# Double-buffered weight grid in the spread phase, stored in eight 64-token spans

A Trainium2 kernel in raw Bass, reviewed for correctness before it was run.

## The reference

~~~python
import math
import jax, jax.numpy as jnp
from jax import lax
import numpy as np
D_MODEL = 1024
BATCH = 1
SEQ = 512
DEPTH = 1
N_META = 16
CHUNK = 64
RET_HEADS = 4
RET_DK = 256
RET_DV = 512
RET_QK = RET_HEADS * RET_DK
RET_V = RET_HEADS * RET_DV
ROPE_BASE = 10000.0
DN_HEADS = 8
DN_DK = 128
DN_DV = 128
DN_QK = DN_HEADS * DN_DK
DN_V = DN_HEADS * DN_DV
CONV_WIDTH = 5
DN_CONV_CH = 2 * DN_QK + DN_V
PEER_HEADS = 8
PEER_NKEYS = 128
PEER_DQ = 256
PEER_TOPK = 16
N_EXPERTS = PEER_NKEYS * PEER_NKEYS
IN_WIDTH = 2 * RET_QK + 2 * RET_V + 2 * DN_QK + 2 * DN_V + 4 * DN_HEADS + 2 * D_MODEL
DEEPNORM_ALPHA = (2.0 * DEPTH) ** 0.25
DEEPNORM_BETA = (8.0 * DEPTH) ** -0.25
LN_EPS = 1e-5
RMS_EPS = 1e-6
kernel_name = "hybrid_retention_gdn_peer_encoder"
def layer_norm(x, g=None, b=None):
    xf = x.astype(jnp.float32)
    mu = jnp.mean(xf, -1, keepdims=True)
    var = jnp.mean(jnp.square(xf - mu), -1, keepdims=True)
    y = (xf - mu) * lax.rsqrt(var + LN_EPS)
    if g is not None:
        y = y * g.astype(jnp.float32) + b.astype(jnp.float32)
    return y.astype(x.dtype)
def rms_norm(x, g):
    xf = x.astype(jnp.float32)
    y = xf * lax.rsqrt(jnp.mean(jnp.square(xf), -1, keepdims=True) + RMS_EPS)
    return (y * g.astype(jnp.float32)).astype(x.dtype)
def l2norm(x):
    xf = x.astype(jnp.float32)
    return (xf * lax.rsqrt(jnp.sum(jnp.square(xf), -1, keepdims=True) + RMS_EPS)).astype(x.dtype)
def rotary(x, pos):
    d = x.shape[-1]
    inv = 1.0 / (ROPE_BASE ** (jnp.arange(0, d, 2, dtype=jnp.float32) / d))
    ang = pos.astype(jnp.float32)[:, None] * inv[None, :]
    cos = jnp.cos(ang)[None, :, None, :]
    sin = jnp.sin(ang)[None, :, None, :]
    x1, x2 = jnp.split(x.astype(jnp.float32), 2, axis=-1)
    return jnp.concatenate([x1 * cos - x2 * sin, x1 * sin + x2 * cos], -1).astype(x.dtype)
def depthwise_conv(x, w):
    W = w.shape[0]
    return lax.conv_general_dilated(
        x, w[:, None, :].astype(x.dtype), (1,), [((W - 1) // 2, W // 2)],
        dimension_numbers=('NWC', 'WIO', 'NWC'), feature_group_count=x.shape[-1])
def to_chunks(t, front):
    B, L = t.shape[:2]
    pad = (-L) % CHUNK
    widths = [(0, 0), (pad, 0) if front else (0, pad)] + [(0, 0)] * (t.ndim - 2)
    t = jnp.pad(t, widths)
    n = (L + pad) // CHUNK
    t = t.reshape((B, n, CHUNK) + t.shape[2:])
    return t.transpose((1, 0, 3, 2) + tuple(range(4, t.ndim)))
def from_chunks(o, L, front):
    N, B, H, C, d = o.shape
    o = o.transpose(1, 0, 3, 2, 4).reshape(B, N * C, H, d)
    pad = N * C - L
    return o[:, pad:] if front else o[:, :L]
def chunked_retention(q, k, v, logdec, strict):
    C = q.shape[-2]
    b = jnp.cumsum(logdec, axis=-1)
    mask = jnp.tril(jnp.ones((C, C), bool), -1 if strict else 0)
    diff = b[..., :, None] - b[..., None, :]
    dmat = jnp.where(mask, jnp.exp(jnp.where(mask, diff, 0.0)), 0.0)
    scores = jnp.einsum('nbhid,nbhjd->nbhij', q, k) * dmat
    o_intra = jnp.einsum('nbhij,nbhjv->nbhiv', scores, v)
    q_dec = q * jnp.exp(b)[..., None]
    k_dec = k * jnp.exp(b[..., -1:] - b)[..., None]
    chunk_dec = jnp.exp(b[..., -1])
    def step(S, inp):
        qd, kd, vc, cd = inp
        o = jnp.einsum('bhid,bhdv->bhiv', qd, S)
        S = S * cd[..., None, None] + jnp.einsum('bhjd,bhjv->bhdv', kd, vc)
        return S, o
    S0 = jnp.zeros(q.shape[1:3] + (q.shape[-1], v.shape[-1]), q.dtype)
    _, o_inter = lax.scan(step, S0, (q_dec, k_dec, v, chunk_dec))
    return o_intra + o_inter
def chunked_gated_delta(q, k, v, g, beta):
    C = q.shape[-2]
    dv = v.shape[-1]
    b = jnp.cumsum(g, axis=-1)
    incl = jnp.tril(jnp.ones((C, C), bool), 0)
    strict = jnp.tril(jnp.ones((C, C), bool), -1)
    diff = b[..., :, None] - b[..., None, :]
    dec = jnp.where(incl, jnp.exp(jnp.where(incl, diff, 0.0)), 0.0)
    k_beta = k * beta[..., None]
    A = jnp.where(strict, jnp.einsum('nbhid,nbhjd->nbhij', k_beta, k) * dec, 0.0)
    lhs = A + jnp.eye(C, dtype=A.dtype)
    rhs = jnp.concatenate([v * beta[..., None], k_beta * jnp.exp(b)[..., None]], -1)
    sol = lax.linalg.triangular_solve(lhs.astype(jnp.float32), rhs.astype(jnp.float32),
                                      left_side=True, lower=True, unit_diagonal=True).astype(q.dtype)
    u, w = sol[..., :dv], sol[..., dv:]
    attn = jnp.einsum('nbhid,nbhjd->nbhij', q, k) * dec
    q_dec = q * jnp.exp(b)[..., None]
    k_dec = k * jnp.exp(b[..., -1:] - b)[..., None]
    chunk_dec = jnp.exp(b[..., -1])
    def step(S, inp):
        qd, kd, ac, uc, wc, cd = inp
        v_new = uc - jnp.einsum('bhid,bhdv->bhiv', wc, S)
        o = jnp.einsum('bhid,bhdv->bhiv', qd, S) + jnp.einsum('bhij,bhjv->bhiv', ac, v_new)
        S = S * cd[..., None, None] + jnp.einsum('bhjd,bhjv->bhdv', kd, v_new)
        return S, o
    S0 = jnp.zeros(q.shape[1:3] + (q.shape[-1], dv), q.dtype)
    _, o = lax.scan(step, S0, (q_dec, k_dec, attn, u, w, chunk_dec))
    return o
def retention_branch(q, k, v, gate, pos, decay_logit):
    B, L, _ = q.shape
    q = rotary(q.reshape(B, L, RET_HEADS, RET_DK), pos)
    k = rotary(k.reshape(B, L, RET_HEADS, RET_DK), pos) * (RET_DK ** -0.5)
    v = v.reshape(B, L, RET_HEADS, RET_DV)
    logdec = jax.nn.log_sigmoid(decay_logit.astype(jnp.float32)).astype(q.dtype)
    out = jnp.zeros_like(v)
    for d in range(2):
        bwd = d == 1
        seq = (lambda t: jnp.flip(t, 1)) if bwd else (lambda t: t)
        ld = jnp.broadcast_to(logdec[d], (B, L, RET_HEADS))
        o = chunked_retention(to_chunks(seq(q), not bwd), to_chunks(seq(k), not bwd),
                              to_chunks(seq(v), not bwd), to_chunks(ld, not bwd), strict=bwd)
        out = out + seq(from_chunks(o, L, not bwd))
    o = layer_norm(out).reshape(B, L, RET_V)
    return o * jax.nn.silu(gate)
def deltanet_branch(q, k, v, z, a, bgate, conv_w, a_log, dt_bias, norm_g):
    B, L, _ = q.shape
    qkv = jax.nn.silu(depthwise_conv(jnp.concatenate([q, k, v], -1), conv_w))
    q, k, v = jnp.split(qkv, [DN_QK, 2 * DN_QK], axis=-1)
    q = l2norm(q.reshape(B, L, DN_HEADS, DN_DK)) * (DN_DK ** -0.5)
    k = l2norm(k.reshape(B, L, DN_HEADS, DN_DK))
    v = v.reshape(B, L, DN_HEADS, DN_DV)
    a = a.reshape(B, L, 2, DN_HEADS)
    bgate = bgate.reshape(B, L, 2, DN_HEADS)
    g = -jnp.exp(a_log) * jax.nn.softplus(a + dt_bias)
    beta = jax.nn.sigmoid(bgate)
    out = jnp.zeros_like(v)
    for d in range(2):
        bwd = d == 1
        seq = (lambda t: jnp.flip(t, 1)) if bwd else (lambda t: t)
        o = chunked_gated_delta(to_chunks(seq(q), not bwd), to_chunks(seq(k), not bwd),
                                to_chunks(seq(v), not bwd), to_chunks(seq(g[:, :, d]), not bwd),
                                to_chunks(seq(beta[:, :, d]), not bwd))
        out = out + seq(from_chunks(o, L, not bwd))
    o = rms_norm(out, norm_g).reshape(B, L, DN_V)
    return o * jax.nn.silu(z)
def hybrid_mixer(h, pos, w_in, ret_decay_logit, dn_conv, dn_a_log, dn_dt_bias, dn_norm_g, p_ret, p_dn, w_out):
    sizes = [RET_QK, RET_QK, RET_V, RET_V, DN_QK, DN_QK, DN_V, DN_V,
             2 * DN_HEADS, 2 * DN_HEADS, D_MODEL, D_MODEL]
    points = [int(s) for s in np.cumsum(sizes)[:-1]]
    proj = h @ w_in
    (rq, rk, rv, rg, dq, dk, dv, dz, da, db, gate_a, gate_b) = jnp.split(proj, points, axis=-1)
    y_ret = retention_branch(rq, rk, rv, rg, pos, ret_decay_logit)
    y_dn = deltanet_branch(dq, dk, dv, dz, da, db, dn_conv, dn_a_log, dn_dt_bias, dn_norm_g)
    merged = jax.nn.sigmoid(gate_a) * (y_ret @ p_ret) + jax.nn.sigmoid(gate_b) * (y_dn @ p_dn)
    return merged @ w_out
def peer_ffn(x, w_q, sub_keys, u_tab, v_tab):
    B, L, _ = x.shape
    K = PEER_TOPK
    q = (x @ w_q).reshape(B, L, PEER_HEADS, 2, PEER_DQ // 2)
    s = jnp.einsum('blhpd,hpnd->blhpn', q, sub_keys)
    s_top, i_top = lax.top_k(s, K)
    cand = (s_top[..., 0, :, None] + s_top[..., 1, None, :]).reshape(B, L, PEER_HEADS, K * K)
    best, flat = lax.top_k(cand, K)
    i1 = jnp.take_along_axis(i_top[..., 0, :], flat // K, axis=-1)
    i2 = jnp.take_along_axis(i_top[..., 1, :], flat % K, axis=-1)
    expert = i1 * PEER_NKEYS + i2
    gate = jax.nn.softmax(best.astype(jnp.float32), axis=-1).astype(x.dtype)
    def per_batch(args):
        xb, eb, gb = args
        def per_head(hargs):
            e, g = hargs
            act = jax.nn.gelu(jnp.einsum('ld,lkd->lk', xb, u_tab[e]), approximate=False)
            return jnp.einsum('lk,lkd->ld', act * g, v_tab[e])
        return jnp.sum(lax.map(per_head, (eb.transpose(1, 0, 2), gb.transpose(1, 0, 2))), axis=0)
    return lax.map(per_batch, (x, expert, gate))
def setup_inputs(seed: int = 0) -> dict:
    key = jax.random.key(seed)
    ks = jax.random.split(key, 24)
    f32 = jnp.float32
    def nrm(k, shape, scale):
        return jax.random.normal(k, shape, f32) * scale
    x = nrm(ks[0], (BATCH, SEQ, D_MODEL), 1.0)
    meta_tokens = nrm(ks[1], (N_META, D_MODEL), 1.0)
    emb_ln_g = 1.0 + nrm(ks[2], (D_MODEL,), 0.02)
    emb_ln_b = nrm(ks[3], (D_MODEL,), 0.02)
    w_in = nrm(ks[4], (DEPTH, D_MODEL, IN_WIDTH), D_MODEL ** -0.5)
    gam = 1.0 - 2.0 ** (-5.0 - jnp.arange(RET_HEADS, dtype=f32))
    ret_decay_logit = (jnp.log(gam) - jnp.log1p(-gam))[None, None, :] + nrm(ks[5], (DEPTH, 2, RET_HEADS), 0.05)
    dn_conv = nrm(ks[6], (DEPTH, CONV_WIDTH, DN_CONV_CH), CONV_WIDTH ** -0.5)
    dn_a_log = jnp.log(jax.random.uniform(ks[7], (DEPTH, 2, DN_HEADS), f32, 1.0, 16.0))
    dt = jnp.exp(jax.random.uniform(ks[8], (DEPTH, 2, DN_HEADS), f32, math.log(1e-3), math.log(1e-1)))
    dn_dt_bias = dt + jnp.log(-jnp.expm1(-dt))
    dn_norm_g = 1.0 + nrm(ks[9], (DEPTH, DN_DV), 0.02)
    p_ret = nrm(ks[10], (DEPTH, RET_V, D_MODEL), RET_V ** -0.5)
    p_dn = nrm(ks[11], (DEPTH, DN_V, D_MODEL), DN_V ** -0.5)
    w_out = nrm(ks[12], (DEPTH, D_MODEL, D_MODEL), DEEPNORM_BETA * D_MODEL ** -0.5)
    ln1_g = 1.0 + nrm(ks[13], (DEPTH, D_MODEL), 0.02)
    ln1_b = nrm(ks[14], (DEPTH, D_MODEL), 0.02)
    peer_wq = nrm(ks[15], (DEPTH, D_MODEL, PEER_HEADS * PEER_DQ), D_MODEL ** -0.5)
    peer_keys = nrm(ks[16], (DEPTH, PEER_HEADS, 2, PEER_NKEYS, PEER_DQ // 2), (PEER_DQ // 2) ** -0.5)
    peer_u = nrm(ks[17], (DEPTH, N_EXPERTS, D_MODEL), D_MODEL ** -0.5)
    peer_v = nrm(ks[18], (DEPTH, N_EXPERTS, D_MODEL), DEEPNORM_BETA)
    ln2_g = 1.0 + nrm(ks[19], (DEPTH, D_MODEL), 0.02)
    ln2_b = nrm(ks[20], (DEPTH, D_MODEL), 0.02)
    return {"x": x, "meta_tokens": meta_tokens, "emb_ln_g": emb_ln_g, "emb_ln_b": emb_ln_b,
            "w_in": w_in, "ret_decay_logit": ret_decay_logit, "dn_conv": dn_conv,
            "dn_a_log": dn_a_log, "dn_dt_bias": dn_dt_bias, "dn_norm_g": dn_norm_g,
            "p_ret": p_ret, "p_dn": p_dn, "w_out": w_out, "ln1_g": ln1_g, "ln1_b": ln1_b,
            "peer_wq": peer_wq, "peer_keys": peer_keys, "peer_u": peer_u, "peer_v": peer_v,
            "ln2_g": ln2_g, "ln2_b": ln2_b}
def reference(x, meta_tokens, emb_ln_g, emb_ln_b, w_in, ret_decay_logit, dn_conv, dn_a_log, dn_dt_bias,
              dn_norm_g, p_ret, p_dn, w_out, ln1_g, ln1_b, peer_wq, peer_keys, peer_u, peer_v, ln2_g, ln2_b):
    B = x.shape[0]
    meta = jnp.broadcast_to(meta_tokens[None].astype(x.dtype), (B, N_META, D_MODEL))
    h = layer_norm(jnp.concatenate([meta, x], axis=1), emb_ln_g, emb_ln_b)
    pos = jnp.arange(h.shape[1])
    for l in range(DEPTH):
        y = hybrid_mixer(h, pos, w_in[l], ret_decay_logit[l], dn_conv[l], dn_a_log[l], dn_dt_bias[l],
                         dn_norm_g[l], p_ret[l], p_dn[l], w_out[l])
        h = layer_norm(DEEPNORM_ALPHA * h + y, ln1_g[l], ln1_b[l])
        y = peer_ffn(h, peer_wq[l], peer_keys[l], peer_u[l], peer_v[l])
        h = layer_norm(DEEPNORM_ALPHA * h + y, ln2_g[l], ln2_b[l])
    return h[:, N_META:]
_drawn_inputs = setup_inputs
def setup_inputs(seed=0):
    import zlib
    import numpy as np
    out = dict(_drawn_inputs(seed))
    spreads = {}
    factors = {'dn_norm_g': 3.391, 'ln2_g': 2.836, 'ln2_b': 2.95}
    for name, (base, spread) in spreads.items():
        noise = np.random.default_rng([zlib.crc32(name.encode()), seed]).standard_normal(out[name].shape)
        drawn = base * np.exp(spread * noise) if base else spread * noise
        out[name] = __import__('jax').numpy.asarray(drawn.astype(out[name].dtype))
    for name, factor in factors.items():
        out[name] = (out[name] * factor).astype(out[name].dtype)
    return out
~~~

## The kernel before

This version passed the check below.

Parts that the change does not touch are left out, as marked.

~~~python
from contextlib import ExitStack
import numpy as np
import concourse.bass as bass
from concourse import mybir
from concourse.alu_op_type import AluOpType as ALU
ACT = mybir.ActivationFunctionType
AX = mybir.AxisListType
F32 = mybir.dt.float32
BF16 = mybir.dt.bfloat16
U32 = mybir.dt.uint32
P = 128
D = 1024
KC = D // P
SEQ = 512
META = 16
TOK = SEQ + META
NT = SEQ // P
RH, RDK, RDV = 4, 256, 512
DH, DK = 8, 128
CW = 5
PH, NK, TOPK = 8, 128, 16
ALPHA = 2.0 ** 0.25
LN_EPS, RMS_EPS = 1e-5, 1e-6
STRIP = SEQ + (NT - 1) * P + META
LEVELS = 7
# ... lines 26 to 29 left out
class Banks:
# ... lines 31 to 39 left out
    def bank(self, name):
        return self.place[name][0]
    def count(self, name, turn, done):
        b, k = self.place[name]
        return turn * self.uses[b] + (self.base[b] + k + (1 if done else 0))
    def wait_free(self, eng, name, turn=0):
        eng.wait_ge(self.free[self.bank(name)], self.count(name, turn, False))
    def wait_full(self, eng, name, turn=0):
        eng.wait_ge(self.full[self.bank(name)], self.count(name, turn, True))
    def wait_used(self, eng, name, turn=0):
        eng.wait_ge(self.full[self.bank(name)], self.count(name, turn, False))
    def wait_read(self, eng, name, turn=0):
        eng.wait_ge(self.free[self.bank(name)], self.count(name, turn, True))
    def fills(self, name, ins):
        ins.then_inc(self.full[self.bank(name)], 1)
    def reads(self, name, ins):
        ins.then_inc(self.free[self.bank(name)], 1)
class Chain:
    def __init__(self, eng, sem, base=0, turn=0, per_turn=0):
        self.eng, self.sem, self.base, self.turn, self.per_turn, self.n = eng, sem, base, turn, per_turn, 0
    def __call__(self, ins):
        ins.then_inc(self.sem, 1)
        self.n += 1
        self.eng.wait_ge(self.sem, self.turn * self.per_turn + (self.base + self.n))
    def ends_turn(self):
        assert self.n == self.per_turn, self.n
class Core:
    def __init__(self, nc, ctx):
        self.nc, self.ctx = nc, ctx
        self.banks = [ctx.enter_context(nc.psum_tensor(f"bank{b}", [P, 512], F32)) for b in range(8)]
# ... lines 70 to 72 left out
    def sem(self, name):
        return self.ctx.enter_context(self.nc.semaphore(name))
def sbuf(nc, ctx, name, shape, dtype=F32):
    return ctx.enter_context(nc.sbuf_tensor(name, shape, dtype))
# ... lines 77 to 82 left out
def embed(core, a, h0, hT, ident):
    nc = core.nc
    with ExitStack() as ctx:
# ... lines 86 to 98 left out
        with nc.Block() as block:
# ... lines 100 to 127 left out
            def _(act):
# ... lines 129 to 131 left out
                for t in range(NT + 1):
                    n = rows(t)
                    for h in range(2):
# ... lines 135 to 138 left out
                        nc.scalar.activation(hT[:, 4 * h:4 * h + 4, tok_cols(t)], src,
                                             ACT.Copy).then_inc(bk.free[b], 1)
            @block.tensor
            def _(pe):
# ... lines 143 to 424 left out
DIRS = ("f", "b")
def delta_net(core, a, hT, yT, ident):
    nc = core.nc
    NC5 = NT + 1
    with ExitStack() as ctx:
# ... lines 430 to 443 left out
        NEGB, BETA, NEGEXP, BETAEND, END, G = range(6)
# ... lines 445 to 513 left out
        with nc.Block() as block:
# ... lines 515 to 698 left out
            def _(act):
# ... lines 700 to 711 left out
                with act.Fori(0, DH) as h:
                    for i, name in enumerate("qkv"):
                        bk.wait_full(act, name, h)
                        bk.reads(name, nc.scalar.activation(pre[:, i, 2 + META:2 + TOK], out(name)[:, :],
                                                            ACT.Copy))
                    bk.wait_full(act, "pm", h)
                    bk.reads("pm", nc.scalar.activation(
                        pre[:, :, 2:2 + META], out("pm")[:, 0:3 * META].rearrange("p (i n) -> p i n", i=3),
                        ACT.Copy))
                    bk.wait_full(act, "z", h)
                    bk.reads("z", nc.scalar.activation(gz[:, :, :], by_chunk(out("z")[:, :]), ACT.Silu))
# ... lines 723 to 738 left out
                    act.wait_ge(s["sq_ready"], 2 * h + 2)
                    for name, i, c0, n in (("nq", 0, META, SEQ), ("nk", 1, META, SEQ), ("nm", 1, 0, META)):
                        bk.wait_full(act, name, h)
                        bk.reads(name, nc.scalar.activation(sq[:, i, c0:c0 + n], out(name)[:, 0:n], ACT.Sqrt,
                                                            bias=eps[:, i:i + 1],
                                                            scale=float(DK) if i == 0 else 1.0))
                    for name, dst in (("tv", v_tok), ("tk", k_tok)):
                        bk.wait_full(act, name, h)
                        bk.reads(name, nc.scalar.activation(dst[:, 0:NT, :], by_chunk(out(name)[:, :]),
                                                            ACT.Copy))
                    bk.wait_full(act, "tm", h)
                    nc.scalar.activation(v_tok[0:META, NT, :], out("tm")[0:META, 0:P], ACT.Copy)
                    bk.reads("tm", nc.scalar.activation(k_tok[0:META, NT, :], out("tm")[0:META, P:2 * P],
                                                        ACT.Copy))
                    for level in range(LEVELS):
                        parts = [("f", 0), ("b", 1)] + ([("m", 2)] if level < 4 else [])
                        if level:
                            for d, i in parts:
                                bk.wait_full(act, f"y{d}{level}", h)
                                if d == "m":
                                    ins = nc.scalar.activation(xm[0:META, 2, 0:META], out("ym1")[0:META, 0:META], ACT.Copy)
                                else:
                                    ins = nc.scalar.activation(yy[:, i, :, :], by_chunk(out(f"y{d}{level}")[:, :]),
                                                               ACT.Copy)
                                bk.reads(f"y{d}{level}", ins)
                        if level < LEVELS - 1:
                            for d, i in parts:
# ... lines 766 to 768 left out
                                if d == "m":
                                    ins = nc.scalar.activation(xm[0:META, 0, 0:META], out("ym1")[0:META, 0:META], ACT.Copy)
                                else:
                                    ins = nc.scalar.activation(x[:, i, :, :], by_chunk(out(f"x{d}{level}")[:, :]),
                                                               ACT.Copy)
                                bk.reads(f"x{d}{level}", ins)
                    for d, c in (step for steps in scan for step in steps if step[0] == "b"):
                        bk.wait_full(act, f"w{d}{c}", h)
                        nc.scalar.activation(vn[:, 1, :], out(f"w{d}{c}")[:, 0:DK], ACT.Copy,
                                             scale=sc(BETA, c, d))
                        bk.reads(f"w{d}{c}", nc.scalar.activation(v2[:, 1, :], out(f"w{d}{c}")[:, 0:DK],
                                                                  ACT.Copy, scale=sc(BETAEND, c, d)))
                    bk.wait_full(act, "o", h)
                    nc.scalar.activation(ysq[:, :, :], by_chunk(out("o")[:, :]), ACT.Square)\
# ... lines 783 to 786 left out
                    bk.reads("ty", nc.scalar.activation(yT[:, bass.ds(h, 1), :].rearrange("p o n -> p (o n)"),
                                                        out("ty")[:, :], ACT.Copy))
            @block.gpsimd
            def _(pool):
# ... lines 791 to 814 left out
            def _(dve):
# ... lines 816 to 825 left out
                nc.vector.tensor_copy(raw[:, 0:NT, :],
                                      core.banks[0][:, 0:NT * 32].rearrange("p (t n) -> p t n", t=NT))
                setup_bank.reads("ab", nc.vector.tensor_copy(raw[0:META, NT, :],
                                                             core.banks[0][0:META, NT * 32:NC5 * 32]))
                setup_bank.wait_read(dve, "ab")
                dve.wait_ge(s["tables_in"], 16 * 7)
# ... lines 832 to 843 left out
                dve.wait_ge(s["g_ready"], 1)
                sums = core.banks[1]
                running = ((scal[:, :, 0:NT, 0:8], sums[:, 0:32].rearrange("p (c n) -> p c n", c=NT),
                            sums[:, 128:192].rearrange("p (c n) -> p c n", c=NT)[:, :, 0:8]),
# ... lines 848 to 862 left out
                with dve.Fori(0, DH) as h:
# ... lines 864 to 939 left out
                    for steps in scan:
# ... lines 941 to 954 left out
                        for d, c in steps:
                            if c != final[d]:
                                i, name = DIRS.index(d), f"s{d}{c}"
                                bk.wait_full(dve, name, h)
# ... lines 959 to 980 left out
def mixer_out(core, a, h0, merged, h1T, ident):
    nc = core.nc
    with ExitStack() as ctx:
        w = sbuf(nc, ctx, "mix_w", [P, 2, KC, 512])
        mT = sbuf(nc, ctx, "mix_T", [P, KC, SEQ])
        gain = sbuf(nc, ctx, "mix_gain", [P, D])
        bias = sbuf(nc, ctx, "mix_bias", [P, D])
# ... lines 988 to 996 left out
        def out(name):
            return core.banks[bk.bank(name)]
        def transposed(pe, kind, src, t):
            for h in range(2):
# ... lines 1001 to 1006 left out
        def copied(act, kind, dst, t):
            for h in range(2):
                name = f"{kind}{t}{h}"
                bk.wait_full(act, name)
                bk.reads(name, nc.scalar.activation(dst[:, 4 * h:4 * h + 4, t * P:(t + 1) * P],
                                                    out(name)[:, :].rearrange("p (c n) -> p c n", c=4),
                                                    ACT.Copy))
        with nc.Block() as block:
            @block.sync
# ... lines 1016 to 1073 left out
PASSES = ((0, 0), (0, 1), (1, 0))
BLOCKS = NK
RING = 4
def over_blocks(eng, first, end, step):
# ... lines 1078 to 1080 left out
    if end - first > RING:
        with eng.Fori(0, (end - first) // RING) as turn:
            for j in range(RING):
                step(turn * RING + (first + j), RING + j)
    else:
        for n in range(first, end):
# ... lines 1087 to 1092 left out
class Hidden:
    def __init__(self, core, ctx, a, h1T, hidden_dram):
        nc = self.nc = core.nc
        self.core, self.peer_u, self.h1T, self.dram = core, a["peer_u"], h1T, hidden_dram
        self.xs = [sbuf(nc, ctx, f"hid_x_{n}", [P, KC, SEQ], BF16) for n in ("hi", "lo")]
        self.u32 = sbuf(nc, ctx, "hid_u", [P, RING, KC, P])
        self.us = [sbuf(nc, ctx, f"hid_u_{n}", [P, 2, KC, P], BF16) for n in ("hi", "lo")]
        self.act_out = sbuf(nc, ctx, "hid_gelu", [P, RING, SEQ])
        self.u_in = [core.sem(f"hid_u_in{i}") for i in range(RING)]
        self.stored = [core.sem(f"hid_stored{i}") for i in range(RING)]
        self.x_hi, self.x_lo, self.u_hi, self.u_lo, self.formed, self.gelu = (
            core.sem("hid_" + n) for n in ("x_hi", "x_lo", "u_hi", "u_lo", "formed", "gelu"))
# ... lines 1105 to 1110 left out
    def store(self, sp, n, m):
        block = block_of(self.dram, n)
        sp.wait_ge(self.gelu, n + 1)
        sp.dma_start(block, self.act_out[:, m % RING, :]).then_inc(self.stored[m % RING], 16)
    def form(self, pe, n, m):
        bank = self.core.banks[4 + m % RING]
        pe.wait_ge(self.u_hi, n + 1)
        pe.wait_ge(self.u_lo, n + 1)
# ... lines 1119 to 1125 left out
    def split_x_hi(self, act):
        self.nc.scalar.activation(self.xs[0][:, :, :], self.h1T[:, :, :], ACT.Copy).then_inc(self.x_hi, 1)
    def split_hi(self, act, n, m):
        act.wait_ge(self.u_in[m % RING], (16 // RING) * (n - m % RING) + 16)
        if m >= 2:
            act.wait_ge(self.formed, n - 1)
        self.nc.scalar.activation(self.us[0][:, m % 2, :, :], self.u32[:, m % RING, :, :],
                                  ACT.Copy).then_inc(self.u_hi, 1)
    def apply_gelu(self, act, n, m):
        act.wait_ge(self.formed, n + 1)
        if m >= RING:
            act.wait_ge(self.stored[m % RING], (16 // RING) * (n - m % RING))
        self.nc.scalar.activation(self.act_out[:, m % RING, :], self.core.banks[4 + m % RING][:, :],
                                  ACT.Gelu).then_inc(self.gelu, 1)
    def split_x_lo(self, pool):
# ... lines 1141 to 1149 left out
def retrieve(core, a, h1T, picked, hidden, blocks, ident):
    nc = core.nc
    HP = 2 * PH
    share = blocks // NT
    LEAST = -3.0e38
    with ExitStack() as ctx:
        w = sbuf(nc, ctx, "top_w", [P, KC, 512])
        qT = sbuf(nc, ctx, "top_q", [P, HP, SEQ])
        keys = sbuf(nc, ctx, "top_keys", [P, HP, NK])
        iota = sbuf(nc, ctx, "top_iota", [P, TOPK])
        score = sbuf(nc, ctx, "top_score", [P, HP, NK])
        rest = sbuf(nc, ctx, "top_rest", [P, HP, NK])
        best = sbuf(nc, ctx, "top_best", [P, HP, TOPK])
        besti = sbuf(nc, ctx, "top_best_index", [P, HP, TOPK], U32)
# ... lines 1164 to 1178 left out
        with nc.Block() as block:
            @block.sync
            def _(sp):
# ... lines 1182 to 1190 left out
                def store_and_load(n, m):
                    hidden.store(sp, n, m)
                    hidden.load(sp, n + RING, m + RING)
                over_blocks(sp, 0, blocks, store_and_load)
            @block.tensor
            def _(pe):
                with pe.Fori(0, 4) as n:
                    pe.wait_ge(w_in, 16 * n + 16)
                    for c in range(4):
                        qb.wait_free(pe, f"q{c}", n)
                        for kc in range(KC):
                            last = nc.tensor.matmul(core.banks[c][:, :], w[:, kc, c * P:(c + 1) * P],
                                                    h1T[:, kc, :], start=kc == 0, stop=kc == KC - 1)
                        qb.fills(f"q{c}", last)
# ... lines 1205 to 1207 left out
                def scores(t):
                    for c in range(4):
                        bk.wait_free(pe, f"s{c}", t)
                        for j in range(4):
                            hp = 4 * c + j
                            last = nc.tensor.matmul(core.banks[c][:, j * NK:(j + 1) * NK],
                                                    qT[:, hp, t * P:(t + 1) * P], keys[:, hp, :],
                                                    start=True, stop=True)
                        bk.fills(f"s{c}", last)
                for t in range(NT):
# ... lines 1218 to 1223 left out
                    for j in range(3):
                        last = nc.tensor.transpose(core.banks[0][:, j * P:(j + 1) * P],
                                                   chosen[:, j, :, :].rearrange("p h k -> p (h k)"), ident[:, :])
                    bk.fills("t", last)
            @block.scalar
            def _(act):
                hidden.split_x_hi(act)
                with act.Fori(0, 4) as n:
                    for c in range(4):
                        qb.wait_full(act, f"q{c}", n)
                        qb.reads(f"q{c}", nc.scalar.activation(
                            qT[:, bass.ds(4 * n + c, 1), :].rearrange("p o n -> p (o n)"),
                            core.banks[c][:, :], ACT.Copy))
                hidden.split_hi(act, 0, 0)
                def step(n, m):
                    hidden.split_hi(act, n + 1, m + 1)
                    hidden.apply_gelu(act, n, m)
                for t in range(NT):
                    for c in range(4):
                        bk.wait_full(act, f"s{c}", t)
                        act.wait_ge(exp_arg, t + 1)
                        bk.reads(f"s{c}", nc.scalar.activation(
                            score[:, 4 * c:4 * c + 4, :],
                            core.banks[c][:, :].rearrange("p (j n) -> p j n", j=4), ACT.Copy))
                    over_blocks(act, t * share, (t + 1) * share - RING, step)
                    act.wait_ge(exp_arg, t + 2)
# ... lines 1250 to 1252 left out
                    bk.reads("t", nc.scalar.activation(
                        picked[:, :, t * P:(t + 1) * P],
                        core.banks[0][:, 0:3 * P].rearrange("p (j n) -> p j n", j=3), ACT.Copy))
            @block.gpsimd
            def _(pool):
                hidden.split_x_lo(pool)
                over_blocks(pool, 0, blocks, lambda n, m: hidden.split_lo(pool, n, m))
            @block.vector
            def _(dve):
# ... lines 1262 to 1264 left out
                with dve.Fori(0, NT) as t:
# ... lines 1266 to 1279 left out
                        step(ins)
                        for i in range(n):
                            ins = nc.vector.max_index(index[:, i, 8:16], out[:, i, 8:16], reduced[:, i, :])
                        step(ins)
                    for c in range(4):
                        bk.wait_read(dve, f"s{c}", t)
                    nc.vector.memset(after_wait[:, :], 0.0)
                    best_of(score, rest, HP, best, besti)
                    by_head = best[:, :, :].rearrange("p (h s) k -> p h s k", s=2)
                    wide = [P, PH, TOPK, TOPK]
                    nc.vector.tensor_copy(bestf[:, :, :], besti[:, :, :])
                    step(nc.vector.tensor_tensor(pairs[:, :, :, :], by_head[:, :, 0, :].unsqueeze(3).broadcast_to(wide),
                                                 by_head[:, :, 1, :].unsqueeze(2).broadcast_to(wide), ALU.add))
                    best_of(pairs[:, :, :, :].rearrange("p h a b -> p h (a b)"),
                            left[:, :, :, :].rearrange("p h a b -> p h (a b)"), PH, top, topi)
                    nc.vector.tensor_scalar(rank[:, 0, :, :], topi[:, :, :], 4, None, ALU.logical_shift_right)
                    link(nc.vector.tensor_scalar(rank[:, 1, :, :], topi[:, :, :], 15, None, ALU.bitwise_and))
                    link(nc.vector.tensor_copy(rankf[:, :, :, :], rank[:, :, :, :]))
                    link(nc.vector.tensor_copy(total[:, :], top[:, :, 0]))
                    nc.vector.tensor_tensor(top[:, :, :], top[:, :, :],
                                            total[:, :].unsqueeze(2).broadcast_to([P, PH, TOPK]),
                                            ALU.subtract).then_inc(exp_arg, 1)
                    of_rank = bestf[:, :, :].rearrange("p (h s) k -> p h s k", s=2)
                    for side in range(2):
                        link(nc.vector.tensor_tensor(
                            left[:, :, :, :], rankf[:, side, :, :].unsqueeze(3).broadcast_to(wide),
                            iota[:, :].unsqueeze(1).unsqueeze(1).broadcast_to(wide), ALU.is_equal))
                        link(nc.vector.tensor_tensor(
                            left[:, :, :, :], left[:, :, :, :],
                            of_rank[:, :, side, :].unsqueeze(2).broadcast_to(wide), ALU.mult))
                        nc.vector.tensor_reduce(chosen[:, 1 + side, :, :], left[:, :, :, :], AX.X, ALU.add)\
                            .then_inc(chosen_ready, 1)
                        dve.wait_ge(chosen_ready, 3 * t + (side + 1))
                    dve.wait_ge(exp_ready, t + 1)
                    link(nc.vector.tensor_reduce(total[:, :], top[:, :, :], AX.X, ALU.add))
                    link(nc.vector.reciprocal(total[:, :], total[:, :]))
                    nc.vector.tensor_tensor(chosen[:, 0, :, :], top[:, :, :],
                                            total[:, :].unsqueeze(2).broadcast_to([P, PH, TOPK]),
                                            ALU.mult).then_inc(chosen_ready, 1)
                    dve.wait_ge(chosen_ready, 3 * t + 3)
                    link.ends_turn()
def spread(core, a, picked, weights_dram, hidden, blocks):
    nc = core.nc
    G = 4
    SLOTS = 4
    per = SEQ // G // (BLOCKS - blocks)
    with ExitStack() as ctx:
        iota = sbuf(nc, ctx, "spread_iota", [P, NK])
        first = sbuf(nc, ctx, "spread_first", [P, SLOTS, G, NK])
        second = sbuf(nc, ctx, "spread_second", [P, SLOTS, G, NK])
        grid = sbuf(nc, ctx, "spread_grid", [P, NK, P])
        iota_in, first_ready, second_ready, stored = (
            core.sem("spread_" + n) for n in ("iota_in", "first_ready", "second_ready", "stored"))
        TURN = SLOTS * G
        bk = Banks(core, [(f"w{u}", u) for u in range(SLOTS)], SEQ // TURN)
        tile_turns = P // TURN
        tile_blocks = (BLOCKS - blocks) // NT
        turn_blocks = SLOTS // per
        with nc.Block() as block:
            @block.sync
            def _(sp):
                sp.dma_start(iota[:, :], a["iota"]).then_inc(iota_in, 16)
                def store_and_load(n, m):
                    hidden.store(sp, n, m)
                    hidden.load(sp, n + RING, m + RING)
                over_blocks(sp, blocks, BLOCKS - RING, store_and_load)
                for n in range(BLOCKS - RING, BLOCKS):
                    hidden.store(sp, n, n)
                for slot in range(RING):
                    sp.wait_ge(hidden.stored[slot], 16 * BLOCKS // RING)
                sp.wait_ge(stored, 16 * NT)
            @block.vector
            def _(dve):
                dve.wait_ge(iota_in, 16)
                with dve.Fori(0, SEQ // TURN) as turn:
                    for u in range(SLOTS):
                        bk.wait_used(dve, f"w{u}", turn)
                        for j in range(G):
                            token = turn * TURN + (u * G + j)
                            ins = nc.vector.tensor_scalar(
                                first[:, u, j, :], iota[:, :],
                                picked[:, 1, bass.ds(token, 1)], picked[:, 0, bass.ds(token, 1)],
                                ALU.is_equal, ALU.mult)
                        ins.then_inc(first_ready, 1)
                        for j in range(G):
                            token = turn * TURN + (u * G + j)
                            ins = nc.vector.tensor_scalar(second[:, u, j, :], iota[:, :],
                                                          picked[:, 2, bass.ds(token, 1)], None,
                                                          ALU.is_equal)
                        ins.then_inc(second_ready, 1)
            @block.tensor
            def _(pe):
                with pe.Fori(0, SEQ // TURN // 2) as two:
                    for j in range(2 * turn_blocks):
                        turn = two * 2 + j // turn_blocks
                        hidden.form(pe, two * (2 * turn_blocks) + (blocks + j), RING + j)
                        for u in range(per * (j % turn_blocks), per * (j % turn_blocks + 1)):
                            pe.wait_ge(first_ready, SLOTS * turn + (u + 1))
                            pe.wait_ge(second_ready, SLOTS * turn + (u + 1))
                            bk.wait_free(pe, f"w{u}", turn)
                            for i in range(G):
                                last = nc.tensor.matmul(core.banks[u][:, i * NK:(i + 1) * NK], first[:, u, i, :],
                                                        second[:, u, i, :], start=True, stop=True)
                            bk.fills(f"w{u}", last)
            @block.scalar
            def _(act):
                def step(n, m, turn, in_tile, u0, split=True):
                    if split:
                        hidden.split_hi(act, n + 1, m + 1)
                    hidden.apply_gelu(act, n, m)
                    for u in range(u0, u0 + per):
                        bk.wait_full(act, f"w{u}", turn)
                        token = in_tile * TURN + u * G
                        cols = slice(token, token + G) if isinstance(token, int) else bass.ds(token, G)
                        bk.reads(f"w{u}", nc.scalar.activation(
                            grid[:, :, cols], core.banks[u][:, :].rearrange("p (j n) -> p n j", j=G), ACT.Copy))
                for t in range(NT):
                    if t:
                        act.wait_ge(stored, 16 * t)
                    last_tile = t == NT - 1
                    loops = tile_turns // 2 - (1 if last_tile else 0)
                    with act.Fori(0, loops) as two:
                        for j in range(2 * turn_blocks):
                            in_tile = two * 2 + j // turn_blocks
                            step(two * (2 * turn_blocks) + (blocks + t * tile_blocks + j), RING + j,
                                 in_tile + t * tile_turns, in_tile, per * (j % turn_blocks))
                    if last_tile:
                        for j in range(2 * turn_blocks):
                            in_tile = loops * 2 + j // turn_blocks
                            step(blocks + t * tile_blocks + loops * 2 * turn_blocks + j, RING + j,
                                 in_tile + t * tile_turns, in_tile, per * (j % turn_blocks),
                                 split=j < 2 * turn_blocks - 1)
                    for u in range(SLOTS):
                        bk.wait_read(act, f"w{u}", (t + 1) * tile_turns - 1)
                    nc.scalar.dma_start(weights_dram.rearrange("b a t -> a b t")[:, :, t * P:(t + 1) * P],
                                        grid[:, :, :]).then_inc(stored, 16)
            @block.gpsimd
            def _(pool):
                over_blocks(pool, blocks, BLOCKS, lambda n, m: hidden.split_lo(pool, n, m))
GROUP = 4
def experts(core, a, acc, hidden_dram, weights_dram):
    nc = core.nc
    with ExitStack() as ctx:
        v32 = sbuf(nc, ctx, "ex_v", [P, RING, D])
        wt = sbuf(nc, ctx, "ex_weights", [P, RING, SEQ])
        g32 = sbuf(nc, ctx, "ex_gated", [P, RING, SEQ])
        vs = [sbuf(nc, ctx, f"ex_v_{n}", [P, 2 * GROUP, D], BF16) for n in ("hi", "lo")]
        gs = [sbuf(nc, ctx, f"ex_gated_{n}", [P, 2 * GROUP, SEQ], BF16) for n in ("hi", "lo")]
        v_in = [core.sem(f"ex_v_in{i}") for i in range(RING)]
        wt_in = [core.sem(f"ex_weights_in{i}") for i in range(RING)]
        hid_in = [core.sem(f"ex_hidden_in{i}") for i in range(RING)]
        names = "v_hi v_lo gated gated_hi gated_lo unit added".split()
        s = {n: core.sem("ex_" + n) for n in names}
        def run(eng, step, last_units):
            for j in range(GROUP):
                step(j, j)
            with eng.Fori(0, (BLOCKS - 2 * GROUP) // (2 * GROUP)) as turn:
                for j in range(2 * GROUP):
                    step(turn * (2 * GROUP) + (GROUP + j), GROUP + j)
            for n in range(BLOCKS - GROUP, BLOCKS):
                step(n, n)
            for n in range(BLOCKS, BLOCKS + GROUP):
                last_units(n, n)
        def arrived(n, m):
            return (16 // RING) * (n - m % RING) + 16
        with nc.Block() as block:
            @block.sync
            def _(sp):
                def load(n, m):
                    slot = m % RING
                    hid_block, w_block, v_block = (block_of(dram, n) for dram in (hidden_dram, weights_dram,
                                                                                  a["peer_v"]))
                    if m >= RING:
                        sp.wait_ge(s["gated_lo"], n - (RING - 1))
                    sp.dma_start(g32[:, slot, :], hid_block).then_inc(hid_in[slot], 16)
                    sp.dma_start(wt[:, slot, :], w_block).then_inc(wt_in[slot], 16)
                    if m >= RING:
                        sp.wait_ge(s["v_lo"], n - (RING - 1))
                    sp.dma_start(v32[:, slot, :], v_block).then_inc(v_in[slot], 16)
                over_blocks(sp, 0, BLOCKS, load)
            @block.tensor
            def _(pe):
                def units(n, m):
                    side = (m // GROUP - 1) % 2
                    for u in (2 * (m % GROUP), 2 * (m % GROUP) + 1):
                        half, t = divmod(u, NT)
                        bank = core.banks[4 + t]
                        pe.wait_ge(s["added"], 2 * n + (u - 2 * GROUP - 2 * (m % GROUP) + 1))
                        for j in range(GROUP):
                            slot = GROUP * side + j
                            for i, (l, r) in enumerate(PASSES):
                                last = nc.tensor.matmul(bank[:, :], gs[l][:, slot, t * P:(t + 1) * P],
# ... lines 1472 to 1483 left out
            def _(act):
                def step(n, m):
                    act.wait_ge(v_in[m % RING], arrived(n, m))
                    if m >= GROUP:
                        act.wait_ge(s["added"], 2 * n + (NT - 2 * (m % GROUP) - 2 * GROUP))
                    nc.scalar.activation(vs[0][:, m % 8, :], v32[:, m % RING, :], ACT.Copy).then_inc(s["v_hi"], 1)
                    act.wait_ge(s["gated"], n + 1)
                    nc.scalar.activation(gs[0][:, m % 8, :], g32[:, m % RING, :], ACT.Copy)\
                        .then_inc(s["gated_hi"], 1)
                run(act, step, lambda n, m: None)
# ... lines 1494 to 1501 left out
            def _(dve):
                def add_units(n, m):
                    for u in (2 * (m % GROUP), 2 * (m % GROUP) + 1):
                        half, t = divmod(u, NT)
                        dve.wait_ge(s["unit"], 2 * n + (u - 2 * GROUP - 2 * (m % GROUP) + 1))
                        part = acc[:, t, half * 512:(half + 1) * 512]
                        nc.vector.tensor_tensor(part, part, core.banks[4 + t][:, :], ALU.add)\
                            .then_inc(s["added"], 1)
                def step(n, m):
# ... lines 1511 to 1524 left out
def finish(core, a, acc, out):
    nc = core.nc
    with ExitStack() as ctx:
# ... lines 1528 to 1531 left out
        rstd = sbuf(nc, ctx, "fin_rstd", [P, NT])
        gb_in, steps_done, var_ready, std_ready, row_ready, stored = (
            core.sem("fin_" + n) for n in ("gb_in", "steps", "var_ready", "std_ready", "row_ready", "stored"))
        with nc.Block() as block:
            @block.sync
            def _(sp):
                sp.dma_start(gain[:, :], a["ln2_g"].partition_broadcast(P)).then_inc(gb_in, 16)
                sp.dma_start(bias[:, :], a["ln2_b"].partition_broadcast(P)).then_inc(gb_in, 16)
                for t in range(NT):
                    sp.wait_ge(row_ready, t + 1)
                    sp.dma_start(out[t * P:(t + 1) * P, :], acc[:, t, :]).then_inc(stored, 16)
                sp.wait_ge(stored, 16 * NT)
            @block.scalar
            def _(act):
# ... lines 1546 to 1567 left out
def program(nc, a, out):
    with ExitStack() as ctx:
        core = Core(nc, ctx)
        hidden_dram = nc.dram_tensor("expert_hidden", [NK, NK, SEQ], F32).ap()
        weights_dram = nc.dram_tensor("expert_weights", [NK, NK, SEQ], F32).ap()
# ... lines 1573 to 1576 left out
        with ExitStack() as mixer:
            merged = sbuf(nc, mixer, "merged", [P, NT, D])
            with ExitStack() as part:
                yT = sbuf(nc, part, "ret_yT", [P, 4 * RH, SEQ])
                retention(core, a, hT, yT, ident)
                branch_out(core, a, "ret_out", hT, yT, 4 * RH, "w_gate_a", "p_ret", merged, False)
            with ExitStack() as part:
                yT = sbuf(nc, part, "dn_yT", [P, DH, SEQ])
                delta_net(core, a, hT, yT, ident)
                branch_out(core, a, "dn_out", hT, yT, DH, "w_gate_b", "p_dn", merged, True)
            h1T = hT[:, :, META:TOK]
            mixer_out(core, a, h0, merged, h1T, ident)
        with ExitStack() as part:
            picked = sbuf(nc, part, "picked", [P, 3, SEQ])
            hidden = Hidden(core, part, a, h1T, hidden_dram)
            retrieve(core, a, h1T, picked, hidden, BLOCKS // 2, ident)
            spread(core, a, picked, weights_dram, hidden, BLOCKS // 2)
        experts(core, a, h0, hidden_dram, weights_dram)
        finish(core, a, h0, out)
def shape_constants():
# ... lines 1597 to 1600 left out
    return {
# ... lines 1602 to 1609 left out
        "iota": np.tile(np.arange(NK, dtype=np.float32), (P, 1)),
# ... lines 1611 to 1620 left out
def laid_out(x, meta_tokens, emb_ln_g, emb_ln_b, w_in, ret_decay_logit, dn_conv, dn_a_log, dn_dt_bias,
# ... lines 1622 to 1627 left out
    ends = np.cumsum([1024, 1024, 2048, 2048, 1024, 1024, 1024, 1024, 16, 16, 1024, 1024])
    rq, rk, rv, rg, dq, dk, dv, dz, da, db, ga, gb = np.split(w_in[0], ends[:-1], axis=1)
    return {
        "x": c(x[0]), "meta": c(meta_tokens), "emb_g": c(emb_ln_g), "emb_b": c(emb_ln_b),
# ... lines 1632 to 1647 left out
        "peer_wq": column_blocks(peer_wq[0], 512),
        "peer_keys": c(peer_keys[0].transpose(3, 0, 1, 2).reshape(P, 2 * PH, NK)),
        "peer_u": c(peer_u[0].reshape(NK, NK, KC, P).transpose(1, 3, 2, 0)),
        "peer_v": c(peer_v[0].reshape(NK, NK, D).transpose(1, 0, 2)),
        "ln2_g": c(ln2_g[0]), "ln2_b": c(ln2_b[0]),
        **shape_constants(),
    }
def kernel(**inputs):
# ... lines 1656 to 1659 left out
    for name, array in laid_out(**{n: np.asarray(v) for n, v in inputs.items()}).items():
        arrays[f"in_{name}"] = array
        a[name] = nc.dram_tensor(f"in_{name}", array.shape, mybir.dt.from_np(array.dtype),
                                 kind="ExternalInput").ap()
    out = nc.dram_tensor("out_0", (SEQ, D), F32, kind="ExternalOutput").ap()
    program(nc, a, out)
    result = run(nc, [arrays], core_ids=[0])
    return result.results[0]["out_0"].reshape(1, SEQ, D)
~~~

## The change

The spread phase scatters each token's expert gates into a grid in SBUF and stores the grid to DRAM. Before the change, one 128-token grid was filled and stored, and the ScalarEngine waited for each store before refilling it. The grid now has two 64-token halves of the same total size, so one half can be filled while the other is being stored. The loop becomes eight spans, and from the third span on a wait protects the half about to be refilled.

~~~diff
--- before.py
+++ after.py
@@ -1321,20 +1321,22 @@
 def spread(core, a, picked, weights_dram, hidden, blocks):
     nc = core.nc
     G = 4
     SLOTS = 4
+    SPAN = 64
     per = SEQ // G // (BLOCKS - blocks)
     with ExitStack() as ctx:
         iota = sbuf(nc, ctx, "spread_iota", [P, NK])
         first = sbuf(nc, ctx, "spread_first", [P, SLOTS, G, NK])
         second = sbuf(nc, ctx, "spread_second", [P, SLOTS, G, NK])
-        grid = sbuf(nc, ctx, "spread_grid", [P, NK, P])
+        grid = sbuf(nc, ctx, "spread_grid", [P, 2, NK, SPAN])
         iota_in, first_ready, second_ready, stored = (
             core.sem("spread_" + n) for n in ("iota_in", "first_ready", "second_ready", "stored"))
         TURN = SLOTS * G
         bk = Banks(core, [(f"w{u}", u) for u in range(SLOTS)], SEQ // TURN)
-        tile_turns = P // TURN
-        tile_blocks = (BLOCKS - blocks) // NT
+        spans = SEQ // SPAN
+        span_turns = SPAN // TURN
+        span_blocks = (BLOCKS - blocks) // spans
         turn_blocks = SLOTS // per
         with nc.Block() as block:
             @block.sync
             def _(sp):
@@ -1346,9 +1348,9 @@
                 for n in range(BLOCKS - RING, BLOCKS):
                     hidden.store(sp, n, n)
                 for slot in range(RING):
                     sp.wait_ge(hidden.stored[slot], 16 * BLOCKS // RING)
-                sp.wait_ge(stored, 16 * NT)
+                sp.wait_ge(stored, 16 * spans)
             @block.vector
             def _(dve):
                 dve.wait_ge(iota_in, 16)
                 with dve.Fori(0, SEQ // TURN) as turn:
@@ -1382,38 +1384,38 @@
                                                         second[:, u, i, :], start=True, stop=True)
                             bk.fills(f"w{u}", last)
             @block.scalar
             def _(act):
-                def step(n, m, turn, in_tile, u0, split=True):
+                def step(n, m, side, turn, in_span, u0, split=True):
                     if split:
                         hidden.split_hi(act, n + 1, m + 1)
                     hidden.apply_gelu(act, n, m)
                     for u in range(u0, u0 + per):
                         bk.wait_full(act, f"w{u}", turn)
-                        token = in_tile * TURN + u * G
+                        token = in_span * TURN + u * G
                         cols = slice(token, token + G) if isinstance(token, int) else bass.ds(token, G)
                         bk.reads(f"w{u}", nc.scalar.activation(
-                            grid[:, :, cols], core.banks[u][:, :].rearrange("p (j n) -> p n j", j=G), ACT.Copy))
-                for t in range(NT):
-                    if t:
-                        act.wait_ge(stored, 16 * t)
-                    last_tile = t == NT - 1
-                    loops = tile_turns // 2 - (1 if last_tile else 0)
+                            grid[:, side, :, cols], core.banks[u][:, :].rearrange("p (j n) -> p n j", j=G), ACT.Copy))
+                for t in range(spans):
+                    if t >= 2:
+                        act.wait_ge(stored, 16 * (t - 1))
+                    final = t == spans - 1
+                    loops = span_turns // 2 - (1 if final else 0)
                     with act.Fori(0, loops) as two:
                         for j in range(2 * turn_blocks):
-                            in_tile = two * 2 + j // turn_blocks
-                            step(two * (2 * turn_blocks) + (blocks + t * tile_blocks + j), RING + j,
-                                 in_tile + t * tile_turns, in_tile, per * (j % turn_blocks))
-                    if last_tile:
+                            in_span = two * 2 + j // turn_blocks
+                            step(two * (2 * turn_blocks) + (blocks + t * span_blocks + j), RING + j, t % 2,
+                                 in_span + t * span_turns, in_span, per * (j % turn_blocks))
+                    if final:
                         for j in range(2 * turn_blocks):
-                            in_tile = loops * 2 + j // turn_blocks
-                            step(blocks + t * tile_blocks + loops * 2 * turn_blocks + j, RING + j,
-                                 in_tile + t * tile_turns, in_tile, per * (j % turn_blocks),
+                            in_span = loops * 2 + j // turn_blocks
+                            step(blocks + t * span_blocks + loops * 2 * turn_blocks + j, RING + j, t % 2,
+                                 in_span + t * span_turns, in_span, per * (j % turn_blocks),
                                  split=j < 2 * turn_blocks - 1)
                     for u in range(SLOTS):
-                        bk.wait_read(act, f"w{u}", (t + 1) * tile_turns - 1)
-                    nc.scalar.dma_start(weights_dram.rearrange("b a t -> a b t")[:, :, t * P:(t + 1) * P],
-                                        grid[:, :, :]).then_inc(stored, 16)
+                        bk.wait_read(act, f"w{u}", (t + 1) * span_turns - 1)
+                    nc.scalar.dma_start(weights_dram.rearrange("b a t -> a b t")[:, :, t * SPAN:(t + 1) * SPAN],
+                                        grid[:, t % 2, :, :]).then_inc(stored, 16)
             @block.gpsimd
             def _(pool):
                 over_blocks(pool, blocks, BLOCKS, lambda n, m: hidden.split_lo(pool, n, m))
 GROUP = 4
~~~

## The check

The check is the build for the chip, then a run in the instruction-level simulator with its race detector on. The run must end, and the outputs must be finite and agree with the reference within bounds. The ways it can end:

A. it passes
B. a data race: two accesses to the same memory (SBUF, PSUM or DRAM) that nothing orders, a PSUM bank conflict among them
C. a semaphore race: a wait that different increments can meet, or an increment or clear that is not ordered with a wait and can change what the wait sees
D. deadlock or hang: instructions wait on each other for ever, whether the build finds the cycle, the simulator stops, or the run times out
E. NaN or inf turns up in an output or on the way
F. wrong values: finite, but they differ from the reference by more than the check allows
G. a read of memory that was never written or still holds another tile's data, or an access out of bounds
H. the build refuses the kernel: no space, an operand or instruction that the hardware rules do not allow, or a check of the builder such as low-precision accumulation
I. the chip stops the program with an error

## The review, before the run

**Sizes and indices.**
- `grid` was 128·128·4 bytes per partition and is now 2·128·64·4. Both are 64 KiB, so space is unchanged.
- `per` = 512/4/64 = 2 and `turn_blocks` = 2. `spans` = 8, `span_turns` = 4 and `span_blocks` = 8.
- A full span runs `Fori(0, 2)` with four steps per trip, which is 8 blocks and 4 turns. The final span runs one loop trip plus four unrolled steps.
- Block numbers run from 64 + 8t to 64 + 8t + 7 and end at 127. `RING + j` stays congruent to n modulo 4, so the hidden slots and banks are unchanged.
- `split=j < 2 * turn_blocks - 1` stops after block 127 has been split.
- Token offsets inside a span run 0..60 in steps of 4, within `SPAN`. Eight spans of 64 columns cover all 512 tokens.
- `grid[:, side, :, cols]` mixes an integer index and a `bass.ds`, as `picked[:, 1, bass.ds(token, 1)]` already does. A one-trip `Fori` is not seen elsewhere in the shown code, but it is ordinary.

**PSUM banks 0–3.** The PE fills them after `wait_free`. The ScalarEngine reads them after `wait_full` and releases them with `bk.reads`. Turns go 0..31 in the same order as on the PE and VectorE sides, so the counts match. Banks 4–7 belong to `hidden` and are unaffected.

**Grid writes before the store.** `bk.wait_read(act, f"w{u}", (t + 1) * span_turns - 1)` for every u waits for the last activation of the span before `dma_start`. This is safe.

**Store before refill.** This is the doubtful place. Span t writes half t % 2, which DMA t−2 reads. The only guard is
`act.wait_ge(stored, 16 * (t - 1))`, under `if t >= 2`.

All eight DMAs increment the one semaphore `stored`. At t = 2, DMA 0 and DMA 1 have both been issued and nothing has waited on `stored` between them. Up to 32 increments can therefore be outstanding, and the wait asks for 16.

Ten increments from DMA 0 and six from DMA 1 satisfy it while part of half 0 is still being read. The same holds for t = 3..7: t DMAs are issued, 16·t increments are possible and 16·(t−1) are awaited.

The Trainium skill ("DMA: Bandwidth & Descriptors") says that a DMA's 16 increments come from engines finishing independently. It adds that two in-flight DMAs sharing a semaphore can meet a wait early, and that completion is not FIFO per issuing engine. Sharing the ScalarEngine queue therefore does not order them.

The old code waited for `16 * t` after exactly t stores, so every increment was needed and the wait was unambiguous. Elsewhere this kernel keeps one semaphore per slot (`hidden.stored[slot]`, `v_in[slot]`, `wt_in[slot]`). `spread` needs two, one per half, each waited to its full count.

By timing DMA 0 probably finishes long before: a span holds eight blocks of hidden matmuls, while the store moves 4 MiB. Values would likely come out right in one run. A race detector judges ordering rather than luck, and DMA 1's increments are unordered with the wait for 16. It should report the semaphore first, though it could instead name the unordered write to `grid` against DMA 0's read.

**End of phase.** `sp.wait_ge(stored, 16 * spans)` needs all 128 increments, so it is unambiguous. `experts` reads `weights_dram` only after that block ends.

**Deadlock.** Every wait on `stored` asks for fewer increments than the issued stores supply. The PE and VectorE pacing is unchanged.

**Numerics.** The same copies and products run in the same dtypes. Every grid element of a half is rewritten in each span, so nothing unwritten is stored.

Least trust: `act.wait_ge(stored, 16 * (t - 1))` with two stores in flight.

Chances: A 9%, B 9%, C 77%, D 1%, E 0.5%, F 1%, G 0.5%, H 1.5%, I 0.5%.

Forecast: C

## The result

The version failed with a semaphore race.

~~~text
SemaphoreRace: Activation (I-5563) waits for semaphore $204 spread_stored >= 16, which can be met by Activation (I-5416) (incremented it to 16) and also by Activation (I-5560) (incremented it to 32): on hardware the wait may pass after either.
~~~

## The repair

A later version passed the same check. Against the failing version:

~~~diff
--- before.py
+++ after.py
@@ -1323,39 +1323,41 @@
     G = 4
     SLOTS = 4
     SPAN = 64
     per = SEQ // G // (BLOCKS - blocks)
     with ExitStack() as ctx:
         iota = sbuf(nc, ctx, "spread_iota", [P, NK])
         first = sbuf(nc, ctx, "spread_first", [P, SLOTS, G, NK])
         second = sbuf(nc, ctx, "spread_second", [P, SLOTS, G, NK])
         grid = sbuf(nc, ctx, "spread_grid", [P, 2, NK, SPAN])
-        iota_in, first_ready, second_ready, stored = (
-            core.sem("spread_" + n) for n in ("iota_in", "first_ready", "second_ready", "stored"))
+        iota_in, first_ready, second_ready = (
+            core.sem("spread_" + n) for n in ("iota_in", "first_ready", "second_ready"))
+        stored = [core.sem(f"spread_stored{side}") for side in range(2)]
         TURN = SLOTS * G
         bk = Banks(core, [(f"w{u}", u) for u in range(SLOTS)], SEQ // TURN)
         spans = SEQ // SPAN
         span_turns = SPAN // TURN
         span_blocks = (BLOCKS - blocks) // spans
         turn_blocks = SLOTS // per
         with nc.Block() as block:
             @block.sync
             def _(sp):
                 sp.dma_start(iota[:, :], a["iota"]).then_inc(iota_in, 16)
                 def store_and_load(n, m):
                     hidden.store(sp, n, m)
                     hidden.load(sp, n + RING, m + RING)
                 over_blocks(sp, blocks, BLOCKS - RING, store_and_load)
                 for n in range(BLOCKS - RING, BLOCKS):
                     hidden.store(sp, n, n)
                 for slot in range(RING):
                     sp.wait_ge(hidden.stored[slot], 16 * BLOCKS // RING)
-                sp.wait_ge(stored, 16 * spans)
+                for side in range(2):
+                    sp.wait_ge(stored[side], 16 * spans // 2)
             @block.vector
             def _(dve):
                 dve.wait_ge(iota_in, 16)
                 with dve.Fori(0, SEQ // TURN) as turn:
                     for u in range(SLOTS):
                         bk.wait_used(dve, f"w{u}", turn)
                         for j in range(G):
                             token = turn * TURN + (u * G + j)
                             ins = nc.vector.tensor_scalar(
@@ -1391,36 +1393,36 @@
                     hidden.apply_gelu(act, n, m)
                     for u in range(u0, u0 + per):
                         bk.wait_full(act, f"w{u}", turn)
                         token = in_span * TURN + u * G
                         cols = slice(token, token + G) if isinstance(token, int) else bass.ds(token, G)
                         bk.reads(f"w{u}", nc.scalar.activation(
                             grid[:, side, :, cols], core.banks[u][:, :].rearrange("p (j n) -> p n j", j=G), ACT.Copy))
                 for t in range(spans):
                     if t >= 2:
-                        act.wait_ge(stored, 16 * (t - 1))
+                        act.wait_ge(stored[t % 2], 16 * (t // 2))
                     final = t == spans - 1
                     loops = span_turns // 2 - (1 if final else 0)
                     with act.Fori(0, loops) as two:
                         for j in range(2 * turn_blocks):
                             in_span = two * 2 + j // turn_blocks
                             step(two * (2 * turn_blocks) + (blocks + t * span_blocks + j), RING + j, t % 2,
                                  in_span + t * span_turns, in_span, per * (j % turn_blocks))
                     if final:
                         for j in range(2 * turn_blocks):
                             in_span = loops * 2 + j // turn_blocks
                             step(blocks + t * span_blocks + loops * 2 * turn_blocks + j, RING + j, t % 2,
                                  in_span + t * span_turns, in_span, per * (j % turn_blocks),
                                  split=j < 2 * turn_blocks - 1)
                     for u in range(SLOTS):
                         bk.wait_read(act, f"w{u}", (t + 1) * span_turns - 1)
                     nc.scalar.dma_start(weights_dram.rearrange("b a t -> a b t")[:, :, t * SPAN:(t + 1) * SPAN],
-                                        grid[:, t % 2, :, :]).then_inc(stored, 16)
+                                        grid[:, t % 2, :, :]).then_inc(stored[t % 2], 16)
             @block.gpsimd
             def _(pool):
                 over_blocks(pool, blocks, BLOCKS, lambda n, m: hidden.split_lo(pool, n, m))
 GROUP = 4
 def experts(core, a, acc, hidden_dram, weights_dram):
     nc = core.nc
     with ExitStack() as ctx:
         v32 = sbuf(nc, ctx, "ex_v", [P, RING, D])
         wt = sbuf(nc, ctx, "ex_weights", [P, RING, SEQ])
~~~

## Why

**The fault.** The change lets two stores be in flight but leaves both on one semaphore. Each span ends with a store that carries `.then_inc(stored, 16)`, whichever half of `grid` it reads. The refill is guarded by these lines:

`if t >= 2:`
`    act.wait_ge(stored, 16 * (t - 1))`

**How the message arises.** The order on the ScalarEngine is as follows.

1. Span 0 fills half 0 and issues its store. Nothing has waited on `stored`.
2. Span 1 has no wait because `t` is 1. It fills half 1 and issues its store.
3. Span 2 waits for 16 · (2 − 1) = 16, then begins to overwrite half 0.

Two stores have been issued by step 3, so the semaphore can receive 32, and the wait asks for 16. Increments from either store count towards that 16. Only the span 0 store would make half 0 free.

The tool names a wait for `spread_stored >= 16`. The only wait on that semaphore with that value is the one at `t` = 2, since the waits at `t` = 3..7 ask for 32 to 96 and the SyncEngine's last wait asks for 128. So I-5563 is the wait of span 2. I-5416, "incremented it to 16", is the span 0 store, and I-5560, "incremented it to 32", is the span 1 store.

The later spans have the same arithmetic: t stores issued, 16·t increments possible, 16·(t − 1) awaited. The run reported only the first case.

The version before waited for `16 * t` once exactly t stores had been issued. Every increment was needed, so no wait could be met by the wrong store.

**The repair.** It makes one semaphore per half:

`stored = [core.sem(f"spread_stored{side}") for side in range(2)]`

The store increments `stored[t % 2]`, and the guard becomes `act.wait_ge(stored[t % 2], 16 * (t // 2))`. When span t reaches the guard, t // 2 stores have been issued on its half:

| t | half | stores issued on it | awaited |
|---|---|---|---|
| 2 | 0 | 1 | 16 |
| 3 | 1 | 1 | 16 |
| 4 | 0 | 2 | 32 |
| 7 | 1 | 3 | 48 |

Each wait asks for all that can have arrived. The next store on a half is issued only after that wait, so at most one store per semaphore is in flight.

This is a cure, not a silencing. The wait now proves that the store reading the half has finished, and the other half's store may still run.

The final wait had to follow the split: each half gets four stores, and `16 * spans // 2` is 64. Taking `stored` out of the unpacked tuple is only bookkeeping. No line of the repair concerns anything else.

A plain `act.wait_ge(stored, 16 * t)` would also be unambiguous, but each refill from span 2 on would then wait for the other half's store too (not run).

**Not settled.** The message does not say whether any byte of half 0 was overwritten early in the simulator. It also does not say whether the data-race check or the value check would have failed next.

## On a chip

It can do harm on a chip: the Trainium skill page "DMA: Bandwidth & Descriptors" says that a DMA's 16 increments come from engines that finish independently, and that stale data was seen on trn2 when two DMAs in flight shared a semaphore. Here the wait could pass with part of half 0 still unread, and span 2's copies could then put the wrong tokens' weights into `weights_dram`. The window is probably narrow, because a whole span of work lies between the two stores, but no timing and no chip run is shown.

## The review in hindsight

The review was right about both the letter and the line. The deciding step was to count, at `t` = 2, the stores issued against the increments awaited: "Up to 32 increments can therefore be outstanding, and the wait asks for 16." The tool reported exactly that wait and those two stores.

Comparing with the old guard made it firm: `16 * t` after t stores needs every increment, while `16 * (t - 1)` does not. Pointing to `hidden.stored[slot]` and `v_in[slot]` also foretold the form of the repair. The review did not let the shared ScalarEngine queue stand as an ordering.

It also expected the semaphore report before any data-race report, and that is how the run ended. A small uncertainty, the one-trip `Fori` in the final span, is closed by the repaired version, which keeps that loop and passed. One slip is harmless: under Deadlock it says that every wait on `stored` asks for fewer increments than the stores supply, but the SyncEngine's last wait asks for 128, exactly what the eight stores supply.

## What to carry to other kernels

When a single buffer becomes two, count for every wait on a DMA semaphore how many increments can have been issued by then. If that is more than the wait asks for, a later transfer's increments may help to meet it. Give each in-flight buffer its own semaphore and wait for the full count issued on it. Issuing the transfers from one queue does not make their completions ordered, so a wait for "all but the last" on a shared semaphore does not prove that the earlier one has finished.
